# A change to a kernel

A Trainium2 kernel in raw Bass. Each change is traced through the code before it is run; then its result is given, and at the end why.

## The inputs

From the reference program:

~~~python
D_MODEL = 2048
BATCH = 1
SEQ = 128
DEPTH = 1
DEC_BATCH = 1
DEC_SEQ = 512
PAST_LEN = 256
GRID_W = 64
N_HEADS = 16
Q_LORA = 512
KV_LORA = 256
D_NOPE = 128
D_ROPE = 64
D_V = 128
ROPE_FREQS = D_ROPE // 4
ROPE_BASE = 10000.0
Q_BLOCK = 128
GM_WIDTH = 2048
GM_GROUPS = 8
GM_GC = GM_WIDTH // GM_GROUPS
CHUNK = 128
N_EXPERTS = 16
D_FF_EXPERT = D_MODEL // 2
EC_FACTOR = 2
IN_SPLITS = (Q_LORA, KV_LORA, D_ROPE, GM_WIDTH, GM_WIDTH, D_MODEL, D_MODEL)
IN_WIDTH = sum(IN_SPLITS)
EPS = 1e-6
kernel_name = "hybrid_mla_gmlp_ec_diffusion_step"
_drawn_inputs = setup_inputs
def setup_inputs(seed: int = 0) -> dict:
    key = jax.random.key(seed)
    ks = jax.random.split(key, 32)
    f = jnp.float32
    nrm = lambda k, shape, s: jax.random.normal(k, shape, f) * s
    L, D, H = DEPTH, D_MODEL, N_HEADS
    return {
        'x_prompt': nrm(ks[0], (BATCH, SEQ, D), 1.0),
        'x_sample': nrm(ks[1], (DEC_BATCH, DEC_SEQ, D), 1.0),
        'c': nrm(ks[2], (DEC_BATCH, D), 1.0),
        'cache_ckv': nrm(ks[3], (DEC_BATCH, L, PAST_LEN, KV_LORA), 1.0),
        'cache_krope': nrm(ks[4], (DEC_BATCH, L, PAST_LEN, D_ROPE), 1.0),
        'c_ctx': nrm(ks[5], (D,), 1.0),
        'g_attn': 1.0 + nrm(ks[6], (L, D), 0.02),
        'g_ffn': 1.0 + nrm(ks[7], (L, D), 0.02),
        'w_ada': nrm(ks[8], (L, D, 6 * D), 0.5 * D ** -0.5),
        'b_ada': nrm(ks[9], (L, 6 * D), 0.02),
        'w_in': nrm(ks[10], (L, D, IN_WIDTH), D ** -0.5),
        'g_qa': 1.0 + nrm(ks[11], (L, Q_LORA), 0.02),
        'w_qb': nrm(ks[12], (L, Q_LORA, H * (D_NOPE + D_ROPE)), Q_LORA ** -0.5),
        'g_kv': 1.0 + nrm(ks[13], (L, KV_LORA), 0.02),
        'w_uk': nrm(ks[14], (L, KV_LORA, H, D_NOPE), KV_LORA ** -0.5),
        'w_uv': nrm(ks[15], (L, KV_LORA, H, D_V), KV_LORA ** -0.5),
        'w_o_mla': nrm(ks[16], (L, H * D_V, D), (H * D_V) ** -0.5),
        'g_sgu': 1.0 + nrm(ks[17], (L, GM_WIDTH), 0.02),
        'w_s': nrm(ks[18], (L, GM_GROUPS, CHUNK, CHUNK), CHUNK ** -0.5),
        'b_s': 1.0 + nrm(ks[19], (L, GM_GROUPS, CHUNK), 0.02),
        'w_o_gm': nrm(ks[20], (L, GM_WIDTH, D), GM_WIDTH ** -0.5),
        'w_out': nrm(ks[21], (L, D, D), D ** -0.5),
        'w_router': nrm(ks[22], (L, D, N_EXPERTS), D ** -0.5),
        'w_e1': nrm(ks[23], (L, N_EXPERTS, D, D_FF_EXPERT), D ** -0.5),
        'w_e3': nrm(ks[24], (L, N_EXPERTS, D, D_FF_EXPERT), D ** -0.5),
        'w_e2': nrm(ks[25], (L, N_EXPERTS, D_FF_EXPERT, D), D_FF_EXPERT ** -0.5),
        'g_final': 1.0 + nrm(ks[26], (D,), 0.02),
    }
def setup_inputs(seed=0):
    import zlib
    import numpy as np
    out = dict(_drawn_inputs(seed))
    spreads = {}
    factors = {'cache_ckv': 8.0,
     'cache_krope': 8.0,
     'g_attn': 2.893,
     'g_ffn': 8.0,
     'g_qa': 8.0,
     'w_qb': 2.703,
     'g_kv': 2.708,
     'w_uk': 3.105,
     'g_sgu': 8.0,
     'b_s': 8.0,
     'g_final': 2.896}
    for name, (base, spread) in spreads.items():
        noise = np.random.default_rng([zlib.crc32(name.encode()), seed]).standard_normal(out[name].shape)
        drawn = base * np.exp(spread * noise) if base else spread * noise
        out[name] = __import__('jax').numpy.asarray(drawn.astype(out[name].dtype))
    for name, factor in factors.items():
        out[name] = (out[name] * factor).astype(out[name].dtype)
    return out
~~~

## The kernel

This version passes the check below. Parts that the changes do not touch are left out, as marked.

~~~python
from contextlib import ExitStack
import numpy as np
import concourse.bass as bass
from concourse import mybir
ALU = mybir.AluOpType
ACT = mybir.ActivationFunctionType
AX = mybir.AxisListType
F32 = mybir.dt.float32
F32R = mybir.dt.float32r
U32 = mybir.dt.uint32
P = 128
D = 2048
KT = D // P
N_CTX, N_LAT = 128, 512
N_TOK = N_CTX + N_LAT
TT = N_TOK // P
# ... lines 17 to 23 left out
GROUPS, GC = 8, D // 8
# ... lines 25 to 27 left out
NC = 512
KG = 4
# ... lines 30 to 43 left out
class Map:
    def __init__(self, nc, at):
        self.nc, self.at = nc, at
    def new(self, name, shape, dtype):
        size = 4 * int(np.prod(shape[1:]))
        t = self.nc.alloc_sbuf_tensor_at(name, list(shape), dtype, offset=self.at)
        self.at += (size + 31) // 32 * 32
        assert self.at <= SBUF_TO, (name, self.at)
        return t
# ... lines 53 to 65 left out
def piece_hi(act, st, n, slot, uses, dst, src):
    act.wait_ge(st.landed[slot], 16 * uses)
    act.wait_ge(st.used, n + 1)
    act.activation(dst, src, ACT.Copy).then_inc(st.hi, 1)
# ... lines 70 to 81 left out
def dense_piece(pe, st, n, g, wslot, W, x_hi, x_lo, acc, acc_ready, acc_free, evacuated, width=NC):
    pe.wait_ge(st.split, n + 1 + st.n_stage)
    for t in range(TT):
        if g == 0 and evacuated is not None:
            pe.wait_ge(acc_free, evacuated + t + 1)
        for j in range(KG):
            k = KG * g + j
            ins = product(pe, acc[t][:, 0:width], x_hi[:, k, bass.ts(t, P)], x_lo[:, k, bass.ts(t, P)],
                          W.hi[:, wslot, bass.ts(j, width)], W.lo[:, wslot, bass.ts(j, width)], k == 0, k == KT - 1)
# ... lines 91 to 99 left out
def phase_front(nc, M, I, W, O):
    m = Map(nc, M.phase_at)
    hT_at = m.at
    M.hT_hi = m.new("hT_hi", [P, KT, N_TOK], F32R)
    M.hT_lo = m.new("hT_lo", [P, KT, N_TOK], F32R)
    M.hT_end = m.at
    half = 4 * (KT // 2) * N_TOK
    raw = Map(nc, hT_at + half)
    x_row = [raw.new(f"x_row{b}", [P, D], F32) for b in range(2)]
    raw = Map(nc, hT_at + 3 * half)
    x_row.append(raw.new("x_row2", [P, D], F32))
    square = raw.new("x_square", [P, D], F32)
    m = Map(nc, M.hT_end)
    ev = m.new("evacuated", [P, TT, NC], F32)
    row2 = m.new("mod_rows2", [P, NC], F32)
    bias2 = m.new("b_rows2", [P, NC], F32)
    M.qk_at = m.at
# ... lines 117 to 123 stand in the diff
    stg_f = [m.new(f"kv_full{b}", [P, 2 * P], F32) for b in range(2)]
    kr = m.new("kr", [P, TT, 2 * D_ROPE], F32)
    kr_cos = m.new("kr_cos", [P, TT, D_ROPE], F32)
    kr_sin = m.new("kr_sin", [P, TT, D_ROPE], F32)
# ... lines 128 to 133 stand in the diff
    M.krT_hi, M.krT_lo = (m.new(f"krT_{h}", [P, N_KEY], F32R) for h in ("hi", "lo"))
    m = Map(nc, kr_at)
    g_q = m.new("g_q", [P, Q_LORA], F32)
    g_kv = m.new("g_kv_rows", [P, KV_LORA], F32)
    table = m.new("rope_rows_sb", [P, TT, 2 * D_ROPE], F32)
    m = Map(nc, M.hT_end)
    xT = m.new("xT", [P, KT, N_TOK], F32)
    m.at = kr_at + 2 * 4 * N_KEY
    b_col = m.new("b_col", [P, GROUPS], F32)
    qst, kst = m.new("q_stats", [P, 4, TT], F32), m.new("kv_stats", [P, 4, TT], F32)
    gsum, gst = m.new("gm_sums", [P, 4, TT], F32), m.new("gm_stats", [P, 4, TT], F32)
    pack = m.new("front_cols", [P, 4, 2 * KT], F32)
    csil = m.new("csil", [P, 2, KT], F32)
# ... lines 147 to 154 left out
    draw = [Map(nc, at).new(f"w_raw{b}", [P, PIECE], F32) for b, at in enumerate((W.hi_at + 8 * PIECE, W.lo_at + 8 * PIECE))]
    acc = [W.stage[:, 2 + r, :] for r in range(2)]
    N_CH = 2 + 4 * D // NC
# ... lines 158 to 165 stand in the diff
        ident0, ident_ok, pack_in, c_sil, c_zero, c_ok, one0, one_ok = (
            sem(n) for n in ("ident0", "ident_ok", "pack_in", "c_sil", "c_zero", "c_ok", "one0", "one_ok"))
# ... lines 168 to 174 left out
        acc_ready, acc_free = sem("in_acc_ready"), sem("in_acc_free")
        b_landed, b_acc, b_sum, b_row = [sem("ada2_in0"), sem("ada2_in1")], sem("ada2_acc"), sem("ada2_sum"), sem("ada2_row")
        st_sem = [M.pool_sem(f"in_store{t}") for t in range(TT)]
# ... lines 178 to 184 stand in the diff
        g_sq, g_sum, g_var, g_std, g_inv, g_hat, g_mm, g_mix, g_tr, g_ev = (
            sem(f"gm_{n}") for n in ("sq", "sum", "var", "std", "inv", "hat", "mm", "mix", "tr", "ev"))
        block = ctx.enter_context(nc.Block())
        def w_piece(t, n):
            return t[:, n % 2, 0:KG * WIDTH[n // KG]]
        def n_stores(c):
            return min(max(c - GV, 0), 4) + max(c - GA, 0)
# ... lines 192 to 197 left out
        def _(sp):
# ... lines 199 to 212 left out
            def load_ada2(n):
                if n >= 2:
                    sp.wait_ge(b_acc, 2 * n - 2)
                else:
                    sp.wait_ge(a_used, KG * A1)
                sp.dma_start(W.stage[:, n % 2, :], I["w_ada2"][n // KT, n % KT]).then_inc(b_landed[n % 2], 16)
# ... lines 219 to 227 left out
            for g in range(KG):
                for q in range(A1):
                    n = A1 * g + q
                    if n >= 4:
                        load_ada(n)
                    if q == A1 // 2:
# ... lines 234 to 241 stand in the diff
            pool.wait_ge(ident0, 1)
            pool.affine_select(out=M.ident[:], in_=M.ident[:], compare_op=ALU.not_equal, fill=1.0, base=0,
                               pattern=[[-1, P]], channel_multiplier=1).then_inc(ident_ok, 1)
# ... lines 245 to 248 left out
            def mod_store(b):
# ... lines 250 to 253 left out
                if b + 1 < BLOCKS:
                    pool.dma_start(bias2[:], I["b_ada2"][b + 1]).then_inc(b_in, 16)
            def chunk_store(c):
                for t in range(TT):
                    pool.wait_ge(acc_free, TT * c + t + 1)
                    pool.dma_start(M.acts[bass.ts(t, P), bass.ts(W_CHUNK[c], NC)], ev[:, t, :]).then_inc(st_sem[t], 16)
            def gv_load(i):
# ... lines 261 to 266 left out
                pool.dma_start(gvs[:], M.acts.rearrange("(t p) n -> p t n", p=P)[:, :, bass.ts(c, NC)]).then_inc(gv_in, 16)
                pool.dma_start(gg[:], I["g_sgu"][:, bass.ts(i, NC)].to_broadcast((P, NC))).then_inc(gv_in, 16)
            def gm_store(i):
                for t in range(TT):
# ... lines 271 to 277 stand in the diff
                             (table[:], I["rope_rows"].rearrange("(t p) n -> p t n", p=P))):
                pool.dma_start(dst, src).then_inc(consts, 16)
            pool.dma_start(past[:].rearrange("p t n -> p (t n)"), I["past_cols"]).then_inc(past_in, 16)
            for t in range(TT):
                pool.wait_ge(q_lo, t + 1)
                for h in range(2):
                    pool.dma_start((M.qaT_lo_d if h else M.qaT_hi_d)[:, :, bass.ts(t, P)],
                                   stg[t % 2][h][:].rearrange("p (j n) -> p j n", j=KG)).then_inc(q_out[t % 2], 16)
            pool.wait_ge(k_hat, 1)
            pool.dma_start(O["new_ckv"][0, 0], ev[:, 0, 0:KV_LORA]).then_inc(ctx_out, 16)
            pool.wait_ge(rot, 2)
            pool.dma_start(O["new_krope"][0, 0], kr[:, 0, 0:D_ROPE]).then_inc(ctx_out, 16)
            for t in range(KEYT):
                pool.wait_ge(k_lo, t + 1)
                for h in range(2):
                    pool.dma_start((M.kvT_lo_d if h else M.kvT_hi_d)[:, :, bass.ts(t, P)],
                                   stg[t % 2][h][:, 0:3 * P].rearrange("p (j n) -> p j n", j=3)).then_inc(kv_out[t % 2], 16)
                if t < TT:
                    pool.dma_start(M.ckvT_d[:, :, bass.ts(t, P)], stg_f[t % 2][:].rearrange("p (j n) -> p j n", j=2)).then_inc(kv_out[t % 2], 16)
            for c in range(GV, GU):
                chunk_store(c)
            mod_store(0)
            for b in range(2):
                pool.wait_ge(kv_out[b], 16 * (11 - 3 * b))
            pool.wait_ge(ctx_out, 32)
            pool.dma_start(wsT[:].rearrange("p g n -> p (g n)"), I["w_sT"]).then_inc(consts2, 16)
            pool.dma_start(b_col[:], I["b_sT"]).then_inc(consts2, 16)
            gv_load(0)
            for i in range(4):
# ... lines 307 to 317 stand in the diff
            for c in range(GA, N_CH):
                chunk_store(c)
# ... lines 320 to 322 left out
            for t in range(TT):
                pool.wait_ge(st_sem[t], 16 * n_stores(N_CH))
            pool.wait_ge(mod_out, 64 * BLOCKS)
            pool.wait_ge(back_in, 64)
        @block.scalar
        def _(act):
# ... lines 329 to 335 left out
            def turned(t):
                for q in range(2):
                    act.wait_ge(x_tr, 4 * t + q + 1)
                    act.activation(xT[:, 4 * q:4 * q + 4, bass.ts(t, P)], ps[q][:].rearrange("p (j n) -> p j n", j=4),
                                   ACT.Copy).then_inc(ev_act, 1)
            def rows(g):
# ... lines 342 to 344 left out
                act.activation(mod_rows[:], ps[5 + g % 2][:, 0:2 * P], ACT.Copy).then_inc(a_rows, 1)
            def modulated(g):
                for k in range(KG * g, KG * g + KG):
                    act.wait_ge(x_mod, 2 * k + 2)
                    act.activation(M.hT_hi[:, k, :], xT[:, k, :], ACT.Copy).then_inc(h_hi, 1)
            def dense_hi(n):
# ... lines 351 to 353 left out
                act.activation(w_piece(W.hi, n), draw[n % 2][:, 0:KG * WIDTH[n // KG]], ACT.Copy).then_inc(d_hi, 1)
            def evacuate(c):
                func = ACT.Copy if c < GV else ACT.Gelu_apprx_tanh if c < GA else ACT.Sigmoid
                for t in range(TT):
# ... lines 358 to 364 left out
                    if 3 <= c <= GU:
                        act.wait_ge(g_sq, TT * (c - 3) + t + 1)
                    if GU < c <= GA:
                        act.wait_ge(g_tr, TT * (c - GU - 1) + t + 1)
                    if n_stores(c):
                        act.wait_ge(st_sem[t], 16 * n_stores(c))
                    act.activation(ev[:, t, 0:WIDTH[c]], ps[t][:, 0:WIDTH[c]], func).then_inc(acc_free, 1)
            def q_turned():
                for t in range(TT):
                    if t >= 2:
                        act.wait_ge(q_out[t % 2], 32 * (t // 2))
                    act.wait_ge(q_tr, t + 1)
                    act.activation(stg[t % 2][0][:], ps[6 + t % 2][:], ACT.Copy).then_inc(q_hi, 1)
            def k_turned():
                for t in range(KEYT):
                    b = t % 2
                    act.wait_ge(q_out[b], 32 * (3 - b))
                    if t >= 2:
                        act.wait_ge(kv_out[b], 48 * (t // 2))
                    if t < TT:
                        act.wait_ge(k_tr, t + 1)
                        act.activation(stg_f[b][:], ps[6 + b][:, 0:2 * P], ACT.Copy)
                    else:
                        act.wait_ge(past_in, 16)
                    act.activation(stg[b][0][:, 0:3 * P], ps[6 + b][:, 0:3 * P] if t < TT else past[:, t - TT, :], ACT.Copy).then_inc(k_hi, 1)
            def gm_turned(i):
# ... lines 391 to 399 stand in the diff
            act.wait_ge(pack_in, 16)
            act.activation(csil[:].rearrange("p s t -> p (s t)"), pack[:, 0, :], ACT.Silu).then_inc(c_sil, 1)
            act.wait_ge(c_sil, 1)
            act.wait_ge(c_zero, 1)
            act.activation(c_st[:, :, 0:2], csil[:].rearrange("p s t -> p t s"), ACT.Copy).then_inc(c_ok, 1)
# ... lines 405 to 409 left out
            for g in range(KG):
                dense_hi(g)
                rows(g)
# ... lines 413 to 418 stand in the diff
                    root(q_var, q_std, qst)
                if c == 2:
                    root(k_var, k_std, kst)
                if c == GU:
                    root(g_var, g_std, gst)
                dense_hi(KG * c + 2)
# ... lines 425 to 432 stand in the diff
        @block.vector
        def _(dve):
            def scaled(t):
                dve.wait_ge(x_sq, t + 1)
                dve.tensor_scalar(st[:, 1, t:t + 1], st[:, 0, t:t + 1], 1.0 / D, EPS, ALU.mult, ALU.add).then_inc(x_var, 1)
# ... lines 438 to 440 left out
                dve.tensor_scalar(x_row[t % 3][:], x_row[t % 3][:], st[:, 3, t:t + 1], None, ALU.mult).then_inc(x_hat, 1)
# ... lines 442 to 446 left out
            def columns(g):
                dve.wait_ge(a_tr, g + 1)
                turn = ps[7][:, 0:2 * P].rearrange("p (h s j r) -> p h s j r", h=2, s=2, j=2)[:, :, :, :, 0:2]
                for h in range(2):
                    dve.tensor_tensor(shift[:, g, h], turn[:, h, 0], b_sh[:, g, h], ALU.add).then_inc(mod_sc, 1)
                    dve.tensor_tensor(gain[:, g, h], turn[:, h, 1], b_sc[:, g, h], ALU.add).then_inc(mod_sc, 1)
                dve.wait_ge(mod_sc, 4 * g + 4)
                for h in range(2):
                    dve.scalar_tensor_tensor(gain[:, g, h], gain[:, g, h], 1.0, g_col[:, g, h], ALU.add, ALU.mult).then_inc(mod_ok, 1)
            def modulate(g):
                dve.wait_ge(mod_ok, 2 * g + 2)
                for k in range(KG):
                    h, j = k % 2, k // 2
                    for r, (a, b) in enumerate(((0, N_CTX), (N_CTX, N_TOK))):
                        part = xT[:, KG * g + k, a:b]
                        dve.tensor_scalar(part, part, gain[:, g, h, j, r:r + 1], shift[:, g, h, j, r:r + 1],
                                          ALU.mult, ALU.add).then_inc(x_mod, 1)
# ... lines 464 to 471 left out
            def accumulate(n):
                b, t = n // KT, n % KT
                dve.wait_ge(b_landed[n % 2], 16 * (n // 2 + 1))
                if t == 0 and b:
                    dve.wait_ge(b_sum, b)
                for r in range(2):
                    if t == 0:
                        ins = dve.tensor_scalar(acc[r], W.stage[:, n % 2, :], csil[:, r, t:t + 1], None, ALU.mult)
                    else:
                        dve.wait_ge(b_acc, 2 * n + r - 1)
                        ins = dve.scalar_tensor_tensor(acc[r], W.stage[:, n % 2, :], csil[:, r, t:t + 1], acc[r], ALU.mult, ALU.add)
                    ins.then_inc(b_acc, 1)
            def mod_rows2(b):
                dve.wait_ge(b_sum, b + 1)
                dve.wait_ge(b_in, 16 * (b + 1))
                if b:
                    dve.wait_ge(mod_out, 64 * b)
                dve.tensor_tensor(row2[:], ps[5][:], bias2[:], ALU.add).then_inc(b_row, 1)
            def squares(done, n, src, dst):
                if n:
                    dve.wait_ge(done, n)
                dve.scalar_tensor_tensor(junk[:, 0:src.shape[-1]], src, 1.0, src, ALU.mult, ALU.mult, accum_out=dst).then_inc(done, 1)
# ... lines 494 to 497 left out
            def q_norm():
# ... lines 499 to 502 left out
                dve.tensor_scalar(qst[:, 1, :], qst[:, 0, :], 1.0 / Q_LORA, EPS, ALU.mult, ALU.add).then_inc(q_var, 1)
                dve.wait_ge(consts, 48)
                inverse(q_std, q_inv, qst)
                for t in range(TT):
                    dve.scalar_tensor_tensor(ev[:, t, :], ev[:, t, :], qst[:, 3, t:t + 1], g_q[:], ALU.mult, ALU.mult).then_inc(q_hat, 1)
            def q_turned():
                for t in range(TT):
                    dve.wait_ge(q_hi, t + 1)
                    dve.tensor_tensor(stg[t % 2][1][:], ps[6 + t % 2][:], stg[t % 2][0][:].bitcast(F32), ALU.subtract).then_inc(q_lo, 1)
            def k_norm():
                dve.wait_ge(acc_free, 2 * TT)
                dve.wait_ge(q_sq, TT)
                for t in range(TT):
                    squares(k_sq, t, ev[:, t, 0:KV_LORA], kst[:, 0, t:t + 1])
                dve.wait_ge(k_sq, TT)
                dve.tensor_scalar(kst[:, 1, :], kst[:, 0, :], 1.0 / KV_LORA, EPS, ALU.mult, ALU.add).then_inc(k_var, 1)
                raw = ev[:, :, KV_LORA:KVR]
                dve.tensor_tensor(kr_cos[:], raw, table[:, :, 0:D_ROPE], ALU.mult).then_inc(rot_part, 1)
                for t in range(TT):
                    for h in range(2):
                        one_t = lambda ap: ap[:, t, :].rearrange("p (a h f) -> p a h f", a=2, h=2)
                        dve.tensor_tensor(one_t(kr_sin)[:, :, h, :], one_t(raw)[:, :, 1 - h, :], one_t(table[:, :, D_ROPE:])[:, :, h, :],
                                          ALU.mult).then_inc(rot_part, 1)
                dve.wait_ge(rot_part, 1 + 2 * TT)
                for h in range(2):
                    dve.tensor_tensor(kr[:, :, bass.ts(h, D_ROPE)], kr_cos[:], kr_sin[:], ALU.add).then_inc(rot, 1)
                inverse(k_std, k_inv, kst)
                for t in range(TT):
                    dve.scalar_tensor_tensor(ev[:, t, 0:KV_LORA], ev[:, t, 0:KV_LORA], kst[:, 3, t:t + 1], g_kv[:],
                                             ALU.mult, ALU.mult).then_inc(k_hat, 1)
# ... lines 533 to 538 left out
            def gv_squares(i):
# ... lines 540 to 542 left out
                for t in range(TT):
                    squares(g_sq, TT * i + t, ev[:, t, :], gsum[:, i, t:t + 1])
            def gm_variance():
                dve.wait_ge(g_sq, 4 * TT)
                dve.tensor_tensor(gsum[:, 0:2, :], gsum[:, 0:2, :], gsum[:, 2:4, :], ALU.add).then_inc(g_sum, 1)
                dve.wait_ge(g_sum, 1)
                dve.tensor_tensor(gst[:, 0, :], gsum[:, 0, :], gsum[:, 1, :], ALU.add).then_inc(g_sum, 1)
                dve.wait_ge(g_sum, 2)
                dve.tensor_scalar(gst[:, 1, :], gst[:, 0, :], 1.0 / D, EPS, ALU.mult, ALU.add).then_inc(g_var, 1)
            def gv_norm(i):
# ... lines 553 to 555 left out
                for t in range(TT):
                    dve.scalar_tensor_tensor(gvs[:, t, :], gvs[:, t, :], gst[:, 3, t:t + 1], gg[:], ALU.mult, ALU.mult).then_inc(g_hat, 1)
            def gm_mixed(i):
                for t in range(TT):
                    dve.wait_ge(g_mm, TT * i + t + 1)
# ... lines 561 to 567 stand in the diff
            for t in range(TT):
                if t + 1 < TT:
                    scaled(t + 1)
# ... lines 571 to 573 left out
            for g in range(KG):
                columns(g)
                modulate(g)
                dense_lo(g)
# ... lines 578 to 592 stand in the diff
                if c == 2 and g == 3:
                    k_turned()
                if GV < c <= GU and g == 1:
                    gv_squares(c - GV - 1)
                if c == GU and g == 1:
# ... lines 598 to 605 stand in the diff
                pe.wait_ge(x_hat, t + 1)
                for q in range(4):
                    if t:
                        pe.wait_ge(*((ev_act, 2 * (t - 1) + q + 1) if q < 2 else (ev_dve, 2 * (t - 1) + q - 1)))
                    for j in range(4):
                        ins = pe.transpose(ps[q][:, bass.ts(j, P)], x_row[t % 3][:, bass.ts(4 * q + j, P)], M.ident[:])
                    ins.then_inc(x_tr, 1)
            def ada(g, q):
# ... lines 614 to 617 left out
                for i in range(2):
                    k = 2 * q + i
                    for j in range(4):
                        c0 = i * 4 * 2 * P + j * 2 * P
                        ins = pe.matmul(ps[5 + g % 2][32 * j:32 * j + 32, 0:2 * P], c_st[:, k, :], W.stage[:, n % 4, c0:c0 + 2 * P],
                                        start=(k == 0), stop=(k == KT - 1), skip_group_check=True)
                ins.then_inc(a_used, 1)
            def columns(g):
# ... lines 626 to 628 left out
                for h in range(2):
                    ins = pe.transpose(ps[7][:, bass.ts(h, P)], mod_rows[:, bass.ts(h, P)], M.ident[:])
                ins.then_inc(a_tr, 1)
            def dense(c, g, t):
# ... lines 633 to 639 left out
                for j in range(KG):
                    k = KG * g + j
                    ins = product(pe, ps[t][:, 0:w], M.hT_hi[:, k, bass.ts(t, P)], M.hT_lo[:, k, bass.ts(t, P)],
                                  W.hi[:, n % 2, bass.ts(j, w)], W.lo[:, n % 2, bass.ts(j, w)], k == 0, k == KT - 1)
# ... lines 644 to 647 left out
            def sum_rows(b):
                pe.wait_ge(b_acc, 2 * KT * (b + 1))
                if b == 0:
                    pe.wait_ge(one_ok, 2)
                    pe.wait_ge(a_rows, KG)
                else:
                    pe.wait_ge(b_row, b)
                for r in range(2):
                    for j in range(4):
                        ins = pe.matmul(ps[5][32 * j:32 * j + 32, :], one[:, r, :], acc[r][:, bass.ts(j, NC)],
                                        start=(r == 0), stop=(r == 1), skip_group_check=True)
                ins.then_inc(b_sum, 1)
            def q_turn(t):
# ... lines 661 to 663 left out
                for j in range(KG):
                    ins = pe.transpose(ps[6 + t % 2][:, bass.ts(j, P)], ev[:, t, bass.ts(j, P)], M.ident[:])
                ins.then_inc(q_tr, 1)
            def k_turn(t):
# ... lines 668 to 673 left out
                for j in range(2):
                    pe.transpose(ps[6 + t % 2][:, bass.ts(j, P)], ev[:, t, bass.ts(j, P)], M.ident[:])
                pe.transpose(ps[6 + t % 2][:, 2 * P:3 * P], kr[:, t, :], M.ident[:]).then_inc(k_tr, 1)
# ... lines 677 to 697 stand in the diff
                turn(t)
            pe.wait_ge(c_ok, 1)
            ada(0, 0)
# ... lines 701 to 721 left out
            for t in range(TT):
                dense(0, KG - 1, t)
            for c in range(1, N_CH):
# ... lines 725 to 731 stand in the diff
                        if GU < c <= GA and g == 0:
# ... lines 733 to 741 stand in the diff
    raw = m.new("hw_raw", [P, 2, HW_Q + HW_K + HW_V], F32)
    part_hi, part_lo = (m.new(f"hw_{h}", [P, 2, HW_Q + HW_K], F32R) for h in ("hi", "lo"))
    table = m.new("rope_cols_sb", [P, N_TOK], F32)
# ... lines 745 to 748 left out
    assert m.at <= M.phase_at
    m = Map(nc, M.phase_at)
# ... lines 751 to 758 left out
    assert m.at <= M.qk_at
    LT = N_LAT // P
    HALF = LAT_KEYS // 2
    with ExitStack() as ctx:
# ... lines 763 to 771 left out
        kv_in, kv_full = M.pool_sem("kv_in"), sem("kv_full_in")
# ... lines 773 to 814 left out
        def _(act):
            def weights(n):
# ... lines 817 to 820 left out
                act.activation(part_hi[:, b, :], raw[:, b, 0:HW_Q + HW_K], ACT.Copy).then_inc(w_hi, 1)
            def evac_qn(n):
                act.wait_ge(pq, n + 1)
                act.activation(qn[n % 2][0][:].rearrange("p (c n) -> p c n", c=2), pair[0][:, :, 0:N_TOK // 2], ACT.Copy).then_inc(e_hi, 1)
            def evac_qr(n):
                act.wait_ge(rot_sum, n + 1)
                act.activation(qr[n % 2][0:D_ROPE, :], rot[0][:], ACT.Copy).then_inc(e_hi, 1)
            def evac_kn(n):
                act.wait_ge(pk, n + 1)
                act.activation(kn[n % 2][0][:].rearrange("p (c n) -> p c n", c=2), pair[0][:, :, 0:N_KEY // 2], ACT.Copy).then_inc(e_hi, 1)
            def evac_v(n):
                act.wait_ge(pv, n + 1)
                act.activation(v[n % 2][0][:, 0:4, :], pair[1][:, 0, :].rearrange("p (t d) -> p t d", t=4), ACT.Copy)
                act.activation(v[n % 2][0][:, 4:KEYT, :], pair[1][:, 1, 0:(KEYT - 4) * P].rearrange("p (t d) -> p t d", d=P), ACT.Copy).then_inc(e_hi, 1)
# ... lines 835 to 840 left out
            def turn_hi(a, u):
# ... lines 842 to 846 left out
                act.activation(pT[0][:, :, bass.ts(u, P)].rearrange("p (c k) q -> p c k q", c=2),
                               lat_scores(u).rearrange("p c (k q) -> p c k q", q=P), ACT.Copy).then_inc(pt_hi, 1)
            def evac_o(a):
# ... lines 850 to 853 left out
                act.activation(o_sb[a % 2][:, N_CTX:], pair[1][:, 0, :], ACT.Copy).then_inc(o_ev, 1)
# ... lines 855 to 886 left out
        def _(dve):
# ... lines 888 to 896 left out
            def rotate(n):
# ... lines 898 to 900 left out
                for c, (x, y) in enumerate(((0, D_ROPE), (D_ROPE, P))):
                    dve.tensor_tensor(rot[c][:].rearrange("p (c n) -> p c n", c=2), pair[1][x:y, :, 0:N_TOK // 2],
                                      table[x:y, :].rearrange("p (c n) -> p c n", c=2), ALU.mult).then_inc(rot_part, 1)
                dve.wait_ge(rot_part, 2 * n + 2)
                dve.tensor_tensor(rot[0][:], rot[0][:], rot[1][:], ALU.add).then_inc(rot_sum, 1)
# ... lines 906 to 917 left out
            def top(a, u):
# ... lines 919 to 925 left out
                dve.tensor_scalar(red[:, 1, both], red[:, 0, both], -SM_SCALE, None, ALU.mult).then_inc(neg_ok, 1)
            def divide(a, u):
# ... lines 928 to 933 left out
                dve.tensor_scalar(prob[u % 2][:], prob[u % 2][:], red[:, 3, cols(u)], None, ALU.mult).then_inc(p_ok, 1)
# ... lines 935 to 1083 left out
def phase_projects(nc, M, I, W):
# ... lines 1085 to 1091 left out
    N_CH = D // NC
# ... lines 1093 to 1097 left out
    with ExitStack() as ctx:
        new = phase_semaphores(ctx, nc)
        sem = lambda n: new(f"proj_{n}")
        ps = [ctx.enter_context(nc.psum_tensor(f"p_ps{b}", [P, NC], F32)) for b in range(8)]
# ... lines 1102 to 1104 left out
        side_in = [M.pool_sem(f"proj_side_in{t}") for t in range(TT)]
        gate_in, stored = [M.pool_sem(f"proj_gate_in{b}") for b in range(2)], [M.pool_sem(f"proj_stored{t}") for t in range(TT)]
        turn_out = [M.pool_sem(f"proj_turn_out{b}") for b in range(2)]
# ... lines 1108 to 1152 left out
        def _(pool):
# ... lines 1154 to 1166 left out
            for c in range(3 * N_CH):
# ... lines 1168 to 1182 left out
                for t in range(TT):
                    if c + 1 < 3 * N_CH:
                        if s == MLA and i == 0:
                            pool.wait_ge(stored[t], 16 * N_CH)
                        if s != MLA:
                            pool.wait_ge(stored[t], 16 * (c + 1 if s == GM else c + 1 - N_CH))
                        load((c + 1) // N_CH, (c + 1) % N_CH, t)
            for t in range(TT):
                pool.wait_ge(stored[t], 16 * 2 * N_CH)
        @block.scalar
        def _(act):
            def weights(n):
# ... lines 1195 to 1197 left out
                act.activation(W.hi[:, n % 2, :], stage(n), ACT.Copy).then_inc(w_h, 1)
            def x_part(s, g):
                act.wait_ge(x_in[g % 2], 16 * (x_at(s, g) // 2 + 1))
                wait_free_group(act, s, g)
                act.activation(x_hi[:, KG * g:KG * g + KG, :], x_raw[:, g % 2], ACT.Copy).then_inc(x_h, 1)
            def back(i):
                for t in range(TT):
# ... lines 1205 to 1208 left out
                    act.activation(turned[:, n % 2], ps[5 + n % 2][:].rearrange("p (j n) -> p j n", j=KG), ACT.Copy).then_inc(tr_ev, 1)
            def last_hi():
                wait_free_group(act, OUT, KG - 1)
                for t in range(TT):
                    n = TT * (N_CH - 1) + t
                    act.wait_ge(tr, n + 1)
                    act.activation(x_hi[:, KT - KG:KT, bass.ts(t, P)], ps[5 + n % 2][:].rearrange("p (j n) -> p j n", j=KG), ACT.Copy).then_inc(x_h, 1)
            weights(0)
            act.wait_ge(x_in[0], 16)
            for k in range(KG):
                act.activation(x_hi[:, k, :], x_raw[:, 0, k, :], ACT.Copy).then_inc(first_h, 1)
# ... lines 1220 to 1238 left out
        def _(dve):
# ... lines 1240 to 1246 left out
            def last_lo():
                for t in range(TT):
                    dve.wait_ge(x_h, 3 * KG - 2 + t + 1)
                    sub(x_lo[:, KT - KG:KT, bass.ts(t, P)], ps[5 + (TT * (N_CH - 1) + t) % 2][:].rearrange("p (j n) -> p j n", j=KG),
                        x_hi[:, KT - KG:KT, bass.ts(t, P)]).then_inc(x_l, 1)
            def combine(s, i):
# ... lines 1253 to 1255 left out
                for t in range(TT):
                    wait_acc(dve, s, i, t)
                    dve.wait_ge(side_in[t], 16 * (c + 1 if s == GM else 2 * c + 2 - N_CH if s == MLA else c + 1 + N_CH))
                    if s == OUT:
                        dve.tensor_tensor(more[:, t, :], ps[t][:], gate[:, i % 2, min(t, 1), :], ALU.mult).then_inc(acc_free, 1)
                        dve.wait_ge(acc_free, TT * c + t + 1)
                        dve.tensor_tensor(side[:, t, :], side[:, t, :], more[:, t, :], ALU.add).then_inc(res, 1)
                    elif s == MLA:
                        dve.tensor_tensor(side[:, t, :], ps[t][:], side[:, t, :], ALU.mult).then_inc(acc_free, 1)
                        dve.wait_ge(acc_free, TT * c + t + 1)
                        dve.tensor_tensor(more[:, t, :], side[:, t, :], more[:, t, :], ALU.add).then_inc(res, 1)
                    else:
                        dve.tensor_tensor(side[:, t, :], ps[t][:], side[:, t, :], ALU.mult).then_inc(acc_free, 1)
# ... lines 1269 to 1336 left out
def phase_route(nc, M, I, W):
    m = Map(nc, M.phase_at)
    M.gates = m.new("gates", [SLOTS, EXPERTS], F32)
    M.rows = m.new("rows", [SLOTS, EXPERTS], U32)
    M.route_at = m.at
# ... lines 1342 to 1356 left out
    with ExitStack() as ctx:
        sem = phase_semaphores(ctx, nc)
        ps = [ctx.enter_context(nc.psum_tensor(f"r_ps{b}", [P, NC], F32)) for b in range(8)]
# ... lines 1360 to 1386 left out
        def _(act):
# ... lines 1388 to 1395 left out
            for t in range(TT):
                if t + 1 < TT:
                    norm(t + 1)
                for q in range(4):
# ... lines 1400 to 1402 left out
                    act.activation(hT[t % 2][:, 4 * q:4 * q + 4, :], ps[q][:].rearrange("p (j n) -> p j n", j=4), ACT.Copy).then_inc(h_ev, 1)
# ... lines 1404 to 1409 left out
        def _(dve):
            def norm(t):
                dve.wait_ge(sq, t + 1)
                dve.tensor_scalar(st[:, 1, t:t + 1], st[:, 0, t:t + 1], 1.0 / D, EPS, ALU.mult, ALU.add).then_inc(var, 1)
# ... lines 1414 to 1416 left out
                if t == 0:
                    dve.wait_ge(rows_in, 80)
                    for r in range(2):
                        dve.scalar_tensor_tensor(gain[:, r, :], gain[:, r, :], 1.0, g_row[:], ALU.add, ALU.mult).then_inc(gain_ok, 1)
                dve.wait_ge(gain_ok, 2)
                dve.scalar_tensor_tensor(xr[t % 2][:], xr[t % 2][:], st[:, 3, t:t + 1], gain[:, min(t, 1), :], ALU.mult, ALU.mult).then_inc(scaled, 1)
                dve.wait_ge(scaled, t + 1)
                dve.tensor_tensor(xr[t % 2][:], xr[t % 2][:], shift[:, min(t, 1), :], ALU.add).then_inc(h_ok, 1)
# ... lines 1425 to 1431 left out
            dve.tensor_scalar(sm[:, 1, :], sm[:, 0, :], -1.0, None, ALU.mult).then_inc(neg, 1)
            for t in range(TT):
# ... lines 1434 to 1436 left out
                dve.tensor_scalar(aff[:, t, :], aff[:, t, :], sm[:, 3, t:t + 1], None, ALU.mult).then_inc(aff_ok, 1)
# ... lines 1438 to 1454 left out
            dve.tensor_scalar(idx_f[:, 0:CAP_LAT], idx_f[:, 0:CAP_LAT], float(N_CTX), None, ALU.add).then_inc(picks, 1)
# ... lines 1456 to 1460 left out
        def _(pe):
# ... lines 1462 to 1478 left out
            for t in range(TT):
                pe.wait_ge(aff_ok, t + 1)
                out = ps[6][0:EXPERTS, 0:P] if t == 0 else ps[5][0:EXPERTS, bass.ts(t - 1, P)]
                pe.transpose(out, aff[:, t, :], M.ident[:]).then_inc(aff_tr, 1)
            pe.wait_ge(picks, 1)
            pe.transpose(ps[7][0:SLOTS, 0:EXPERTS], val[:], M.ident[0:EXPERTS, 0:EXPERTS])
            pe.transpose(ps[7][0:SLOTS, EXPERTS:2 * EXPERTS], idx_f[:], M.ident[0:EXPERTS, 0:EXPERTS]).then_inc(pick_tr, 1)
def phase_experts(nc, M, I, W):
# ... lines 1487 to 1504 left out
    with ExitStack() as ctx:
# ... lines 1506 to 1508 left out
        gathered, scattered = M.pool_sem("gathered"), M.pool_sem("scattered")
# ... lines 1510 to 1535 left out
        def _(pool):
# ... lines 1537 to 1544 left out
            def scatter(e):
# ... lines 1546 to 1549 left out
                pool.indirect_dma_start(out=M.xn, out_offset=bass.IndirectOffsetOnAxis(ap=cur_s[:, 0:1], axis=0),
                                        in_=y[:], in_offset=None, compute_op=ALU.add).then_inc(scattered, 16)
# ... lines 1552 to 1563 left out
        def _(act):
# ... lines 1565 to 1569 left out
            def rows_hi(e, g):
                act.wait_ge(x_tr, 3 * e + g + 4)
                dst, src = turned_rows(e, g, True)
                act.activation(dst, src, ACT.Copy).then_inc(x_hi, 1)
# ... lines 1574 to 1576 left out
            def hidden_hi(e):
                act.wait_ge(h_tr, e + 1)
                act.activation(hT_hi[:].rearrange("p (c k) n -> p c k n", c=2), pair[3][:, :, 0:HK // 2 * SLOTS].rearrange("p c (k n) -> p c k n", n=SLOTS),
                               ACT.Copy).then_inc(h_hi, 1)
# ... lines 1581 to 1816 left out
def build(nc, I, O, phases=99):
    outer = ExitStack()
    M, W = Names(), Names()
    M.pool_sem = lambda name: outer.enter_context(nc.semaphore(name))
    keep = Map(nc, SBUF_FROM)
    M.ident = keep.new("ident", [P, P], F32)
    M.c_st = keep.new("c_st", [P, KT, 32], F32)
    W.at = keep.at
# ... lines 1825 to 1829 left out
    M.phase_at = keep.at
    dram = lambda name, shape: nc.dram_tensor(name, shape, F32, kind="Internal").ap()
    M.mod = dram("mod", [2, 6 * D])
    M.acts = dram("acts", [N_TOK, 4 * D])
    M.oaT = dram("oaT", [D, N_TOK])
    M.ma = dram("ma", [N_TOK, D])
    M.mT = dram("mT", [D, N_TOK])
    M.xn = dram("xn", [N_TOK, D])
    M.h2 = dram("h2", [N_TOK, D])
    M.obT = dram("obT", [D, N_TOK])
    rounded = lambda name, shape: nc.dram_tensor(name, shape, F32R, kind="Internal").ap()
    M.qaT_hi_d, M.qaT_lo_d = (rounded(f"qaT_{h}_d", [P, KG, N_TOK]) for h in ("hi", "lo"))
    M.kvT_hi_d, M.kvT_lo_d = (rounded(f"kvT_{h}_d", [P, 3, N_KEY]) for h in ("hi", "lo"))
    M.ckvT_d = dram("ckvT_d", [P, 2, N_TOK])
# ... lines 1844 to 1889 left out
    arrays, I, O = {}, {}, {}
# ... lines 1891 to 1901 left out
        I[name] = nc.dram_tensor(f"in_{name}", a.shape, mybir.dt.from_np(a.dtype), kind="ExternalInput").ap()
# ... lines 1903 to 1907 left out
~~~

## The check

Each version is built for the chip and then run in the instruction-level simulator with its race detector on. The run must end, and the outputs must be finite and agree with the reference within bounds. A version can fail by a data race, a semaphore race, a deadlock, NaN or inf, wrong values, a read of memory that it has not written, or a refusal by the build. The simulator fills memory that was never written with NaN and refuses most reads of bytes that still belong to an earlier tile. The race detector takes semaphore waits and drains, with what follows from them, as order. Queue order serves between TensorE's matmuls and transposes, except in the row-tile case below; on another engine it does not order a compute instruction's write after an earlier compute instruction's read, whatever the distance. It also counts as data races, when nothing orders them, two engines on one PSUM bank and 32-partition quadrant, reads included; two matmuls from different row tiles of one tiling mode into one bank and quadrant; and two Pool instructions in which different Q7 cores both read or both write the same 16 partitions, the cores being counted from each operand's start partition. A wait on an engine's compute instruction covers its earlier compute instructions. Most reads of SBUF or PSUM bytes last written under another tensor's name are refused, padding included.

## Change 1, to the kernel above

~~~diff
--- before.py
+++ after.py
@@ -117,7 +117,7 @@
     gvs = m.new("gv_slice", [P, TT, NC], F32)
     gg = m.new("g_gm", [P, NC], F32)
     wsT = m.new("wsT", [P, GROUPS, P], F32)
-    gmT = m.new("gm_turned", [P, 2, KG, P], F32)
+    m.at += 4 * 2 * KG * P
     kr_at = m.at
     m = Map(nc, M.qk_at)
     stg = [[m.new(f"qk_{h}{b}", [P, NC], F32R) for h in ("hi", "lo")] for b in range(2)]
@@ -128,6 +128,7 @@
     past = m.new("past_cols", [P, 2, 3 * P], F32)
     junk = m.new("square", [P, NC], F32)
     assert m.at <= kr_at
+    gmT = Map(nc, kr_at - 4 * 2 * KG * P).new("gm_turned", [P, TT, KG, P], F32)
     m = Map(nc, M.qk_at)
     M.qaT_hi, M.qaT_lo = (m.new(f"qaT_{h}", [P, KG, N_TOK], F32R) for h in ("hi", "lo"))
     m.at = kr_at
@@ -158,8 +159,10 @@
     WIDTH = [Q_LORA, KVR] + [NC] * (N_CH - 2)
     GV, GU, GA = 2, 6, 10
     W_CHUNK = {c: c - 2 + 4 if c < GU else c - 6 if c < GA else c - 2 for c in range(2, N_CH)}
-    ADA2 = KG
     BLOCKS = 4
+    ADA2_AT = [n for n in range(2 * KG, KG * N_CH) if n not in (2 * KG + 1, 2 * KG + 3)]
+    ADA2_AT = sorted(ADA2_AT + [n for n in range(12 * KG, KG * N_CH) if n % KG == 3][:BLOCKS * KT - len(ADA2_AT)])
+    assert len(ADA2_AT) == BLOCKS * KT
     with ExitStack() as ctx:
         sem = phase_semaphores(ctx, nc)
         ps = [ctx.enter_context(nc.psum_tensor(f"i_ps{b}", [P, NC], F32)) for b in range(8)]
@@ -178,7 +181,8 @@
         b_in, mod_out = M.pool_sem("i_b_in"), M.pool_sem("i_mod_out")
         consts, consts2, past_in = M.pool_sem("qk_consts"), M.pool_sem("gm_consts"), M.pool_sem("past_in")
         ctx_out, gv_in, back_in = M.pool_sem("ctx_out"), M.pool_sem("gv_in"), M.pool_sem("qk_back_in")
-        q_out, kv_out, g_out = ([M.pool_sem(f"{n}{b}") for b in range(2)] for n in ("q_out", "kv_out", "gm_out"))
+        q_out, kv_out = ([M.pool_sem(f"{n}{b}") for b in range(2)] for n in ("q_out", "kv_out"))
+        g_out = [M.pool_sem(f"gm_out{t}") for t in range(TT)]
         q_sq, q_var, q_std, q_inv, q_hat, q_tr, q_hi, q_lo = (sem(f"q_{n}") for n in ("sq", "var", "std", "inv", "hat", "tr", "hi", "lo"))
         k_sq, k_var, k_std, k_inv, k_hat, k_tr, k_hi, k_lo = (sem(f"k_{n}") for n in ("sq", "var", "std", "inv", "hat", "tr", "hi", "lo"))
         rot_part, rot = sem("k_rot_part"), sem("k_rot")
@@ -234,8 +238,9 @@
                         load_in(g)
             for n in range(KG, KG * N_CH):
                 load_in(n)
-                if n - ADA2 < BLOCKS * KT:
-                    load_ada2(n - ADA2)
+                for i, at in enumerate(ADA2_AT):
+                    if at == n:
+                        load_ada2(i)
         @block.gpsimd
         def _(pool):
             pool.memset(M.ident[:], 0.0).then_inc(ident0, 1)
@@ -271,7 +276,7 @@
                     n = TT * i + t
                     pool.wait_ge(g_ev, n + 1)
                     pool.dma_start(M.obT.rearrange("(k p) n -> p k n", p=P)[:, KG * i:KG * i + KG, bass.ts(t, P)],
-                                   gmT[:, n % 2]).then_inc(g_out[n % 2], 16)
+                                   gmT[:, t]).then_inc(g_out[t], 16)
             pool.wait_ge(h_lo, KT)
             pool.dma_start(bias2[:], I["b_ada2"][0]).then_inc(b_in, 16)
             for dst, src in ((g_q[:], I["g_qa"].to_broadcast((P, Q_LORA))), (g_kv[:], I["g_kv"].to_broadcast((P, KV_LORA))),
@@ -307,11 +312,12 @@
                 if i < 3:
                     gv_load(i + 1)
                 gm_store(i)
-                if i == 2:
+                if i == 3:
                     mod_store(1)
             pool.wait_ge(g_mm, TT * 4)
+            for t in range(TT):
+                pool.wait_ge(g_out[t], 16 * 4)
             for b in range(2):
-                pool.wait_ge(g_out[b], 16 * TT * 2)
                 pool.wait_ge(q_out[b], 32 * (3 - b))
             for dst, src in ((M.qaT_hi, M.qaT_hi_d), (M.qaT_lo, M.qaT_lo_d), (M.krT_hi, M.kvT_hi_d[:, 2, :]), (M.krT_lo, M.kvT_lo_d[:, 2, :])):
                 pool.dma_start(dst[:], src).then_inc(back_in, 16)
@@ -391,9 +397,9 @@
                 for t in range(TT):
                     n = TT * i + t
                     act.wait_ge(g_tr, n + 1)
-                    if n >= 2:
-                        act.wait_ge(g_out[n % 2], 16 * (n // 2))
-                    act.activation(gmT[:, n % 2], ps[7][:].rearrange("p (j n) -> p j n", j=KG), ACT.Copy).then_inc(g_ev, 1)
+                    if i:
+                        act.wait_ge(g_out[t], 16 * i)
+                    act.activation(gmT[:, t], ps[6 + n % 2][:].rearrange("p (j n) -> p j n", j=KG), ACT.Copy).then_inc(g_ev, 1)
             def root(var, std, stats):
                 act.wait_ge(var, 1)
                 act.activation(stats[:, 2, :], stats[:, 1, :], ACT.Sqrt).then_inc(std, 1)
@@ -413,6 +419,8 @@
                 modulated(g)
             for c in range(1, N_CH):
                 dense_hi(KG * c)
+                if c == 2:
+                    q_turned()
                 evacuate(c - 1)
                 dense_hi(KG * c + 1)
                 if c == 1:
@@ -425,8 +433,6 @@
                 if GU < c <= GA:
                     gm_turned(c - GU - 1)
                 dense_hi(KG * c + 3)
-                if c == 1:
-                    q_turned()
                 if c == 2:
                     k_turned()
             evacuate(N_CH - 1)
@@ -561,7 +567,7 @@
                     dve.wait_ge(acc_free, TT * (GU + i) + t + 1)
                     for h in range(2):
                         c = slice(h * GC, (h + 1) * GC)
-                        ins = dve.scalar_tensor_tensor(ev[:, t, c], ps[6][:, c], b_col[:, 2 * i + h:2 * i + h + 1], ev[:, t, c], ALU.add, ALU.mult)
+                        ins = dve.scalar_tensor_tensor(ev[:, t, c], ps[6 + (TT * i + t) % 2][:, c], b_col[:, 2 * i + h:2 * i + h + 1], ev[:, t, c], ALU.add, ALU.mult)
                     ins.then_inc(g_mix, 1)
             dve.memset(c_st[:], 0.0).then_inc(c_zero, 1)
             scaled(0)
@@ -578,15 +584,18 @@
                 modulated(g)
             for n in range(KG, KG * N_CH):
                 dense_lo(n)
-                i = n - ADA2
-                if i and i % KT == 0 and i <= BLOCKS * KT:
-                    mod_rows2(i // KT - 1)
-                if i < BLOCKS * KT:
-                    accumulate(i)
                 c, g = n // KG, n % KG
+                if GU < c <= GA and g == 1:
+                    gm_mixed(c - GU - 1)
+                for b in range(BLOCKS):
+                    if ADA2_AT[KT * b + KT - 1] == n - 1:
+                        mod_rows2(b)
+                for i, at in enumerate(ADA2_AT):
+                    if at == n:
+                        accumulate(i)
                 if c == 1 and g == 1:
                     q_norm()
-                if c == 1 and g == 3:
+                if c == 2 and g == 0:
                     q_turned()
                 if c == 2 and g == 1:
                     k_norm()
@@ -598,8 +607,7 @@
                     gm_variance()
                 if GU <= c < GA and g == 2:
                     gv_norm(c - GU)
-                if GU < c <= GA and g == 1:
-                    gm_mixed(c - GU - 1)
+            mod_rows2(BLOCKS - 1)
         @block.tensor
         def _(pe):
             def turn(t):
@@ -677,21 +685,23 @@
             def gm_mix(i, t):
                 n = TT * i + t
                 pe.wait_ge(g_hat, n + 1)
-                if n:
-                    pe.wait_ge(g_mix, n)
+                if n >= 2:
+                    pe.wait_ge(g_mix, n - 1)
                 else:
                     pe.wait_ge(consts2, 32)
                     pe.wait_ge(k_lo, KEYT)
+                if t < 2 and i:
+                    pe.wait_ge(g_ev, TT * i)
                 for h in range(2):
-                    ins = pe.matmul(ps[6][:, bass.ts(h, GC)], wsT[:, 2 * i + h, :], gvs[:, t, bass.ts(h, GC)], start=True, stop=True)
+                    ins = pe.matmul(ps[6 + n % 2][:, bass.ts(h, GC)], wsT[:, 2 * i + h, :], gvs[:, t, bass.ts(h, GC)], start=True, stop=True)
                 ins.then_inc(g_mm, 1)
             def gm_turn(i, t):
                 n = TT * i + t
-                pe.wait_ge(g_mix, n + 1)
-                if n:
-                    pe.wait_ge(g_ev, n)
+                pe.wait_ge(g_mix, TT * i + max(t, 1) + 1)
+                if n >= 2:
+                    pe.wait_ge(g_ev, n - 1)
                 for j in range(KG):
-                    ins = pe.transpose(ps[7][:, bass.ts(j, P)], ev[:, t, bass.ts(j, P)], M.ident[:])
+                    ins = pe.transpose(ps[6 + n % 2][:, bass.ts(j, P)], ev[:, t, bass.ts(j, P)], M.ident[:])
                 ins.then_inc(g_tr, 1)
             pe.wait_ge(ident_ok, 1)
             for t in range(3):
@@ -725,7 +735,7 @@
                 for g in range(KG):
                     for t in range(TT):
                         dense(c, g, t)
-                        if c == 1 and g == 2:
+                        if c == 1 and g == 3:
                             q_turn(t)
                         if c == 2 and g == 2:
                             k_turn(t)
@@ -733,9 +743,9 @@
                             gm_mix(c - GU - 1, t)
                         if GU < c <= GA and g == 1:
                             gm_turn(c - GU - 1, t)
-                    i = KG * c + g - ADA2
-                    if i % KT == KT - 1 and i < BLOCKS * KT:
-                        sum_rows(i // KT)
+                    for b in range(BLOCKS):
+                        if ADA2_AT[KT * b + KT - 1] == KG * c + g:
+                            sum_rows(b)
 HW_Q, HW_K, HW_V = KG * 2 * P, 2 * D_NOPE, 2 * D_V
 def phase_heads(nc, M, I, W):
     m = Map(nc, W.at)
~~~

### Trace

1. The hunks in order.
- gmT: its 4·2·4·128 = 4096 bytes stay reserved below kr_at; a new gmT [P, 5, 4, 128] (10240 bytes) starts at kr_at − 4096 and ends at kr_at + 6144.
- ADA2 becomes the list ADA2_AT: 64 positions.
- g_out: five semaphores, one per t.
- sp: load_ada2(i) at ADA2_AT[i].
- gm_store: gmT[:, t], g_out[t].
- mod_store(1) moves from i == 2 to i == 3; the final waits are over g_out[t] ≥ 64.
- ACT gm_turned: gmT[:, t], ps[6 + n % 2], waits g_out[t] ≥ 16·i.
- ACT q_turned moves from the end of c == 1 to c == 2, after dense_hi(8).
- DVE: gm_mixed bank; loop reordered; q_turned at c == 2, g == 0; mod_rows2(3) last.
- PE: gm_mix and gm_turn on alternating banks 6/7; q_turn at g == 3; sum_rows at ADA2_AT positions.

2. ADA2_AT count. N_CH = 2 + 8192/512 = 18, so n runs to 71. range(8, 72) is 64 values, less 9 and 11 gives 62. The second term would add n in 48..71 with n % 4 == 3, the first 64 − 62 = 2 of them: 51 and 55. These are already present, so 51 and 55 occur twice. Sorted length is 64 and the assert holds. Each loop uses enumerate with `at == n`, so a duplicate gives two loads and two accumulates in one n. The list is: 8, 10, 12..51, 51, 52..55, 55, 56..71. Index: 8→0, 10→1, 12→2, n→n−10 up to 51→41, 51→42, 52→43, 55→46, 55→47, 56→48, 71→63. Block ends: index 15 → n = 25; index 31 → n = 41; index 47 → 55; index 63 → 71.

3. Does the doubled 55 disturb mod_rows2 or sum_rows? ADA2_AT[47] = 55, unique for b = 2. DVE runs mod_rows2(2) at n − 1 == 55, so n = 56, before accumulate(48), which waits b_sum ≥ 3. PE runs sum_rows(2) after the dense group of n = 55; it waits b_acc ≥ 96, which DVE produces inside n = 55 by accumulate(46) and (47). Block 3 ends at 71, for which n = 72 never comes, and the trailing mod_rows2(3) serves it. PE's sum_rows(3) runs in c = 17, g = 3. Closed.

4. Does sp's load chain stall? load_ada2(i) waits b_acc ≥ 2i − 2, meaning accumulate(i − 2) is done. load_in(n) precedes it; its waits are left out. At n = 51, load 41 needs accumulate(39) (n = 49) and load 42 needs accumulate(40) (n = 50). DVE at n = 50 needs dense_lo(50), whose load_in(50) was issued earlier. Then load_in(52) follows. No cycle. W.stage slots n % 2 alternate by index. The first load at n = 8 waits a_used ≥ KG·A1, as before. acc[r] uses W.stage slots 2, 3, written later than before.

5. The mod rows and the Pool. mod_store(b) presumably waits b_row ≥ b + 1, and stores row2; then loads bias2 for b + 1. mod_rows2(1) waits b_in ≥ 32, issued after mod_store(0), and mod_out ≥ 64. DVE runs mod_rows2(1) at n = 42 (c = 10, g = 2), after gm_mixed(3) at n = 41. mod_store(0) on Pool stands before gv_load(0), after chunk_store of c = 2..5. It needs b_row 1, from DVE at n = 26 (c = 6, g = 2). chunk_store(5) waits acc_free 30, evacuate(5), ACT at c = 6 start.
Then gv_load(0) follows mod_store(0) in Pool. DVE at n = 26: the order is dense_lo(26), mod_rows2(0), accumulate(16), then at c = 6, g = 2 gv_norm(0), which needs gv_in, from gv_load(0). b_row increments before that, so it closes. mod_rows2(0) needs sum_rows(0), on PE after dense of n = 25; that waits b_acc ≥ 32, from accumulate(15) on DVE at n = 25. At n = 25 DVE also runs gv_squares(3) and gm_variance, which need evacuate(5) only. Closed.

6. mod_store(1) sits at Pool i == 3 after gm_store(3). gm_store(3) waits g_ev 20, from ACT gm_turned(3) in c = 10 after dense_hi(42). b_row 2 comes from DVE at n = 42. DVE's mod_rows2(1) needs b_in 32, issued after mod_store(0), done long before. PE sum_rows(1) follows the group of n = 41. Then the Pool waits and goes on to chunk_store(10..). mod_store(2) and (3) lie in left-out lines 320 to 322. DVE mod_rows2(2) at n = 56 needs b_in 48 (Pool after mod_store(1)): Pool position is past at c = 10. mod_rows2(3) after all the loop needs mod_out ≥ 192 and b_in 64, from mod_store(2), whose printed position is unknown, yet it depends on b_row 3 and chunk stores only: chunk_store(17) needs evacuate(17), which needs PE's last dense, while PE sum_rows(3) waits b_row ≥ 3 from n = 56. ACT's evacuation of c needs st_sem stores, Pool in order. No cycle if `mod_store(2)` stands after the chunk stores.

7. Does the DVE reorder create a cycle at gm_mixed? At n = 4c + 1, DVE runs dense_lo(n), gm_mixed(c − 7). gm_mixed(i) waits g_mm for all five t (PE at g = 0 of c) and acc_free for chunk GU + i = c − 1 (evacuate(c − 1) by ACT after dense_hi(4c)). The evacuation of chunk c − 1 waits, for GU < c − 1 ≤ 10, g_tr of the previous round. PE group order: c, g = 0: dense(c, 0, t) then gm_mix(i, t). dense(c, 0, t) waits acc_free from evacuate(c − 1). gm_mix(i, t) with n ≥ 2 waits g_mix ≥ n − 1. For t = 2 in round i, n − 1 = 5i + 1, so it needs the mix of t = 0, done by DVE at n = 4c + 1, after dense_lo(4c + 1).

8. Does dense_lo(4c + 1) need PE beyond c, g = 0, t = 2? W.lo slot (4c + 1) % 2 was used by piece 4c − 1, and draw slot likewise; dense pieces of c − 1, g = 3 are completed on PE before c, g = 0. So dense_lo(4c + 1) can run. The next ACT dense_hi(4c + 2) needs slot 4c free, after g = 0 ends; not needed by mix. ACT at that point: dense_hi(4c), evacuate(c − 1), dense_hi(4c + 1). Fine. In gm_mixed(i), DVE waits g_mm per t, interleaving with PE. Before, accumulate stood ahead of gm_mixed at n; now gm_mixed is ahead, so accumulate at n follows. No cycle: sum_rows at n = 41 needs accumulate(31) at n = 41 after gm_mixed(3), which needs only g = 0's gm_mix. PE g = 1 has gm_turn before sum_rows(1).

9. PSUM banks 6/7. gm_mix(i, t), bank 6 + n % 2, n = 5i + t. Round 0: mixes on 6, 7, 6, 7, 6. Mix n waits g_mix ≥ n − 1, i.e. DVE read of mix n − 2 done: same bank. For t < 2 in round i ≥ 1 it waits g_ev ≥ 5i, all previous transposes evacuated. Does mix n = 5 (bank 7) also have mix 3's read done? g_mix ≥ 4 yes. Turn in round i: gm_turn(i, 0) waits g_mix ≥ 5i + 2; its bank 6 + (5i) % 2 was also used by mixes t = 0, 2, 4. Mix t = 4 of bank 6 (round 0) is written by PE in group g = 0, and its DVE read gives g_mix 5. gm_turn(0, 0) at n = 0 waits only g_mix ≥ max(0, 1) + 1 = 2. So PE could write bank 6 by the transpose while the DVE read of ps[6] for mix 2 or 4 is pending?

10. PE order settles what is already known: mix 4 waited g_mix ≥ 3, so mixes t = 0, 1, 2 are read. Mix 3 (bank 7) and mix 4 (bank 6) may be unread when g = 0 ends. Then PE runs dense(c, 1, 0), then gm_turn(i, 0). dense(c, 1, 0) waits for the weights of n = 4c + 1 (dense_lo(4c + 1)), which DVE runs before gm_mixed. Is the turn really placed per t? The loop is `for t: dense(c, g, t); if g == 1: gm_turn(c − GU − 1, t)`. So turn 0 writes bank 6 + n % 2 after a wait g_mix ≥ 2, while the DVE instructions of gm_mixed for t = 4 read ps[6 + 4 % 2] = ps[6]. Nothing in the printed lines makes PE wait for g_mix 5 before turn 0.

11. Follow it in time for round 0. DVE mix 4 is two scalar_tensor_tensor reads of ps[6][:, 0:256] and [:, 256:512]; g_mix reaches 5 after. PE's turn 0 writes ps[6][:, 0:512], with n = 0, so the second wait is skipped. The earlier PE waits that could cover mix 4: dense(7, 1, 0) waits on dense_lo(29), issued on DVE before gm_mixed(0); it does not cover it. Its acc_free wait concerns g = 0 groups. Turn 1 waits g_mix ≥ 2, turn 2 ≥ 3, turn 4 ≥ 5. So the bank 6 write of turn 0 is unordered with the reading of mix 4; likewise turn 1 on bank 7 with mix 3. Does dense's left-out part (lines 633 to 639) hold some wait at g = 1? By its parameters it waits weights and acc_free; a wait on g_mix there is not shown and dense is unchanged.
Why then `max(t, 1)`? In the changed wait it covers the pair t = 0, 1 on the assumption that mixes and turns interleave; g = 0 and g = 1 being separate loops, the assumption would need t = 4.

12. Is the placement of gm_mix exactly g == 0? The lines: `if GU < c <= GA and g == 0:` gm_mix, then `g == 1` gm_turn. Yes: all five mixes precede all turns on PE. So the write destroys mix 4's data before it is added, or is flagged first: two accesses to one bank and quadrant, PE write against DVE read, unordered. Any hidden cover by ev? turn reads ev[:, t] only. By timing: mix 4 is issued after dense(7, 0, 4); dense(7, 1, 0) of 12 or so matmuls gives DVE time, yet the detector counts only waits and drains, not timing.

13. Remaining: gmT's tail over kr_at..+6144: overlays xT, g_q (2048), g_kv (1024), table (from 3072), krT (read back after g_out 64). First gm_turned is at c = 7, after q_norm and k_norm; ACT's g_tr wait follows g_mix, DVE after those reads. gmT is written before the stores read it. krT reload waits every g_out. Closed.

14. q_turned: PE q_turn at c = 1, g = 3 waits on q_lo for t ≥ 2 (bank 6 + t % 2). ACT's q_turned comes after dense_hi(8), which needs W slot 0's piece 6 used by PE at c = 1, g = 2: done before. dense_lo(8) on DVE precedes q_turned there, likewise. evacuate(1) follows q_turned; PE then finishes. Closed.

15. The finding is step 9 to 12: gm_turn(i, 0) and (i, 1) write banks whose t = 4 and t = 3 mixed reads by DVE no wait covers. Forecast: a data race on PSUM banks 6 and 7, on every schedule as far as order is concerned; other places close, and wrong values would be second. Unseen waits in dense are the doubt.

Verdict before the run: it fails with a data race (chance of passing: 12 in 100).

### Result

The version failed with a data race.

~~~text
PsumBankConflict: PSUM bank conflict (core 0): DVE READ(i_ps6) and the earlier PE WRITE(i_ps6) both use PSUM bank 6, partitions 0-31, and nothing orders them: the earlier instruction is PE instruction #2153 and engine DVE is only synchronized with PE instructions through #2137.
Prior Instruction I-4639 :  PE Matmult out=[dt.float32@i_ps6_set+384:[[512, 128], [1, 128]]] in=[dt.float32@ident_49_set:[[128, 128], [1, 128]], dt.float32@evacuated_60_set+384:[[2560, 128], [1, 128]]] start_tensor_calc=True stop_tensor_calc=True is_transpose=True tile_size=(128, 128) tile_position=(0, 0)  update:S[gm_tr]++1
Current Instruction I-1912 : DVE TensorScalarPtr wait:S[in_acc_free]>=35 out=[dt.float32@evacuated_60_set+2048:[[2560, 128], [1, 256]]] in=[dt.float32@i_ps6_set:[[512, 128], [1, 256]], dt.float32@b_col_86_set:[[8, 128], [1, 1]], dt.float32@evacuated_60_set+2048:[[2560, 128], [1, 256]]] op0=AluOpType.add reverse0=False op1=AluOpType.mult reverse1=False apply_transpose=False is_tensor_scalar_addr=False is_scalar_tensor_tensor=True is_tensor_tensor_scan=False negate_second_output=False 
~~~

## Trying a fix

Steps 9 to 12 found it. The DVE read with in_acc_free>=35 and evacuated+2048 is t = 4 of round 0; PE's I-4639, evacuated+384, is turn 0's last transpose. The repair must make every round's first turn wait for all TT mixed reads, covering banks 6 and 7.

~~~diff
--- before.py
+++ after.py
@@ -698,5 +698,5 @@
             def gm_turn(i, t):
                 n = TT * i + t
-                pe.wait_ge(g_mix, TT * i + max(t, 1) + 1)
+                pe.wait_ge(g_mix, TT * (i + 1))
                 if n >= 2:
                     pe.wait_ge(g_ev, n - 1)
~~~

Turn 0 of each round now starts after g_mix reaches 5i + 5, so DVE has read every mix in both banks; the next round's mixes already wait for g_ev. The new risk is a deadlock, but DVE reaches gm_mixed(i) after dense_lo(4c + 1) and needs only group 0's mixes and ACT's evacuation of chunk c - 1, none of them behind group 1. The left-out waits around the moved q_turned and mod_store remain the main doubt. Chance of passing: 84 in 100.

The patched version passed the check.

The run confirms that the wait for `TT * (i + 1)` orders the turns after DVE's mixed reads in the simulator; the patched version was not run on a chip. The patch cures the fault and adds no more order than turn 0 needs, since mix 4 shares its bank. It gives up the overlap of a round's first turns, and of the `dense` matmuls behind them, with its last mixed reads. No try tested the unchanged hunks one by one.

## Why change 1 failed

The deciding rule, from the check's text, is that two engines on one bank and quadrant need an order. The Trainium skill's PSUM page says the hardware does not arbitrate, so a chip run can collide, or the transpose can overwrite the mix before DVE reads it. Before the change these lines were protected because mixes used only `ps[6]` and turns only `ps[7]`, so no turn could write a bank that held an unread mix.

The trace in hindsight. Steps 9 to 12 decided it, and they hold. Steps 6, 8, 11 and 14 lean on left-out lines: the place of `mod_store(2)` and `mod_store(3)`, the waits in `dense`, and the opening of `q_turn`. The failing run settles the doubt in step 11, since no hidden wait in `dense` covers mix 4. In the patched version's passing run the check found no fault in the doubled entries 51 and 55, the moved mod rows, the wider `gmT` and the later `q_turned`, taken together. The second gap named in steps 11 and 15, turn 1 against mix 3 on bank 7, is closed by the same wait.

To carry over. When two kinds of PE output begin to share alternating PSUM banks, check each first write of one kind against the last read of the other kind in that bank, using the real loop order and wait counts. Here five mixes all precede the turns, so a wait for two of them leaves the last mix in each bank uncovered.
